# A change to a kernel

A Trainium2 kernel in raw Bass. Each change is traced through the code before it is run; then its result is given, and at the end why.

## The inputs

From the reference program:

~~~python
D_MODEL = 1024
BATCH = 1
SEQ = 256
DEPTH = 1
D_MIX = D_MODEL
ATTN_HEAD_DIM = 64
ATTN_HEADS = (D_MIX // 2) // ATTN_HEAD_DIM
ATTN_KV_HEADS = 2
ATTN_WIDTH = ATTN_HEADS * ATTN_HEAD_DIM
ATTN_KV_WIDTH = ATTN_KV_HEADS * ATTN_HEAD_DIM
WINDOW = 128
BLOCK = 128
ROPE_THETA = 10000.0
GLA_HEADS = 4
GLA_WIDTH = D_MIX - ATTN_WIDTH
GLA_DV = GLA_WIDTH // GLA_HEADS
GLA_DK = GLA_DV // 2
GLA_QK_WIDTH = GLA_HEADS * GLA_DK
GLA_GATE_RANK = 16
GLA_GATE_TAU = 16.0
GLA_CHUNK = 64
D_FF = 2816
PLE_DIM = 256
EPS = 1e-6
IN_SIZES = (ATTN_WIDTH, ATTN_KV_WIDTH, ATTN_KV_WIDTH,
            GLA_QK_WIDTH, GLA_QK_WIDTH, GLA_WIDTH, GLA_GATE_RANK, GLA_WIDTH)
D_IN = sum(IN_SIZES)
DEPTH_2 = 2
N_AB_LAYERS = (DEPTH_2 + 1) // 2
N_C_LAYERS = DEPTH_2 // 2
M_HEADS = 4
M_QK_DIM = 64
M_V_DIM = 128
M_CHUNK = 64
GATE_SOFTCAP = 15.0
G_HEADS = 4
G_K_DIM = 128
G_V_DIM = 128
G_CHUNK = 64
SHORT_CONV = 4
C_HEADS = 8
C_K_DIM = D_MODEL // C_HEADS
C_V_DIM = D_MODEL // C_HEADS
C_CHUNK = 32
def setup_inputs(seed=0):
    out = dict(first_inputs(seed))
    for name, value in second_inputs(seed + 1).items():
        if name != "x":
            out[name + "_2"] = value
    return out
def setup_inputs(seed=0):
    import zlib
    import numpy as np
    out = dict(_drawn_inputs(seed))
    spreads = {}
    factors = {'q_norm': 6.104,
     'k_norm': 5.215,
     'attn_sinks': 31.34,
     'ple_gate_norm': 3.801,
     'ffn_conv_b_2': 2.739}
    for name, (base, spread) in spreads.items():
        noise = np.random.default_rng([zlib.crc32(name.encode()), seed]).standard_normal(out[name].shape)
        drawn = base * np.exp(spread * noise) if base else spread * noise
        out[name] = __import__('jax').numpy.asarray(drawn.astype(out[name].dtype))
    for name, factor in factors.items():
        out[name] = (out[name] * factor).astype(out[name].dtype)
    return out
~~~

## The kernel

This version passes the check below. Parts that the changes do not touch are left out, as marked.

~~~python
from contextlib import ExitStack
import numpy as np
import concourse.bass as bass
from concourse import mybir
F32 = mybir.dt.float32
F32R = mybir.dt.float32r
U32 = mybir.dt.uint32
ALU = mybir.AluOpType
ACT = mybir.ActivationFunctionType
AX_X = mybir.AxisListType.X
P = 128
SEQ = 256
NT = SEQ // P
D = 1024
KC = D // P
# ... lines 16 to 19 left out
BANK = 512
RING = 6
# ... lines 22 to 49 left out
class Steps:
# ... lines 51 to 53 left out
    def sem(self, name):
        if name not in self.sems:
            self.sems[name] = self.ctx.enter_context(self.nc.semaphore(name))
        return self.sems[name]
    def did(self, engine, name):
        assert name not in self.made, name
        self.count[engine] = self.count.get(engine, 0) + 1
        self.made[name] = (f"{engine}_done", self.count[engine])
        return self.sem(f"{engine}_done"), 1
    def after(self, name):
        if self.numbered is None:
            return self.sem("pe_done"), 1
        s, n = self.numbered[name]
        return self.sem(s), n
def build(nc, A, out, numbered, stop=None):
    const_at, _ = shape_constants()
    ctx = ExitStack()
    with ctx:
        steps = Steps(nc, ctx, numbered)
        after = steps.after
        def sb(name, shape, dt=F32):
            return ctx.enter_context(nc.sbuf_tensor(name, shape, dt))
        def sem(name):
            return ctx.enter_context(nc.semaphore(name))
# ... lines 78 to 80 left out
        xh = sb("xh", [P, KC, SEQ], F32R)
        xl = sb("xl", [P, KC, SEQ], F32R)
# ... lines 83 to 86 left out
        const = sb("const", [P, A["const"].shape[1]])
# ... lines 88 to 90 left out
        psum = ctx.enter_context(nc.psum_tensor("psum", [P, 8, BANK], F32))
# ... lines 92 to 100 left out
        def bank(b, a=0, n=BANK):
            return psum[:, b, a:a + n]
# ... lines 103 to 107 left out
        cg = arena[:, 2048:4096].rearrange("p (a g c t) -> p a g c t", a=2, g=2, c=2)
        nrm = arena[:, 11776:13824].rearrange("p (t d) -> p t d", t=NT)
        emb = arena[:, 0:2048].rearrange("p (t d) -> p t d", t=NT)
        sgm = arena[:, 2048:4096].rearrange("p (t d) -> p t d", t=NT)
        taps = sb("taps", [P, 2, 4, 2 * FC])
        p_hi, p_lo = sb("p_hi", [P, 2, SEQ], F32R), sb("p_lo", [P, 2, SEQ], F32R)
        rope = arena[:, 11168:11680].rearrange("p (a b n) -> p a b n", a=2, b=2)
        loaded = [sem(f"loaded{n}") for n in range(RING)]
        hi_done = sem("hi_done")
        lo_done = sem("lo_done")
        used = sem("used")
        sg_ready = sem("sg_ready")
        hp_ready = sem("hp_ready")
        hid_turn = sem("hid_turn")
        hid_hi = sem("hid_hi")
        hid_lo = sem("hid_lo")
        conv_mid = sem("conv_mid")
        conv_one = sem("conv_one")
        conv_all = sem("conv_all")
# ... lines 127 to 132 stand in the diff
        out_sem = sem("stored")
        ng = A["norm_gains_2"]
        GAINS = [("ffn0", [A["ffn1_norm"][0]], "first_gain"), ("mix0", [A["mix_norm"][0]], "mix0.n11"),
                 ("ffn1", [A["ffn2_norm"][0]], "ffn1.n11"), ("emb", [A["ple_norm"][0]], "emb.e1"),
                 ("ple", [A["ple_gate_norm"][0]], "ple.n11"),
                 ("ab", [ng[0, 0]], "ab.n11"), ("abh", [A["ab_m_norm_2"][0], A["ab_g_norm_2"][0]], "ab.last"),
                 ("abp", [ng[0, 1]], "abo.p11"),
                 ("ffn2", [ng[0, 2]], "ffn2.n11"), ("ffn2p", [ng[0, 3]], "ffn2.p11"),
                 ("hg", [ng[1, 0]], "hg.n11"), ("hgh", [A["c_norm_2"][0]], "hg.last"), ("hgp", [ng[1, 1]], "hgo.p11"),
                 ("ffn3", [ng[1, 2]], "ffn3.n11"), ("ffn3p", [ng[1, 3]], "ffn3.p11")]
        gain_at, counts = {}, [0, 0]
        for n, (name, parts, last_use) in enumerate(GAINS):
            counts[n % 2] += 16 * len(parts) if n else 0
            gain_at[name] = (n, counts[n % 2])
        def pool_gain(pool, name):
            n, _ = gain_at[name]
            if n >= 2:
                pool.wait_ge(*after(GAINS[n - 2][2]))
# ... lines 151 to 162 left out
        SWIGLU = [(A["ffn1_w_gate"][0], A["ffn1_w_up"][0], A["ffn1_w_down"][0]),
                  (A["ffn2_w_gate"][0], A["ffn2_w_up"][0], A["ffn2_w_down"][0])]
        CONVFF = [(A["ffn_w_up_2"][l][:, 0:F], A["ffn_w_up_2"][l][:, F:2 * F], A["ffn_w_down_2"][l]) for l in range(2)]
        FFN = SWIGLU + CONVFF
# ... lines 167 to 169 left out
            total_slots += slots
        def sp_slot(sp, s, i, shape, parts):
            if not (isinstance(i, int) and s + RING * i < RING):
                sp.wait_ge(lo_done, 2 * (s - RING) + 2 + 2 * RING * i)
            a, b = shape
            view = raw[:, s % RING, 0:a * b].rearrange("p (a b) -> p a b", a=a)
            for where, src in parts:
                dst = view[where] if isinstance(where, tuple) else view[:, where, :]
                sp.dma_start(dst, src).then_inc(loaded[s % RING], 16)
        def sp_gate_up(sp, s, i, n, g, halves=(0, 1)):
            wg, wu, _ = FFN[n]
            for k in halves:
                sp_slot(sp, s + k, i, (4, 512), [
                    ((slice(None), slice(None), slice(256 * j, 256 * j + 256)),
                     w.rearrange("(k p) n -> p k n", p=P)[:, 4 * k:4 * k + 4, bass.ds(g * GROUP, GROUP)])
                    for j, w in enumerate((wg, wu))])
        def sp_down(sp, s, i, n, g):
            wd = FFN[n][2].rearrange("(f p) n -> p f n", p=P)
# ... lines 188 to 201 stand in the diff
                sp_gate_up(sp, s - 2, 0, n, 0)
            else:
                sp_first_slot(sp)
                sp_gate_up(sp, 0, 0, 0, 0, halves=(1,))
            def body(i):
                for half in range(2):
                    sp_gate_up(sp, s + 3 * half, i, n, i * 2 + half + 1)
                    sp_down(sp, s + 3 * half + 2, i, n, i * 2 + half)
            ffn_loop(sp, body)
            s += 3 * (GROUPS - 3)
            for m in (0, 1):
                sp_gate_up(sp, s + 2 * m, 0, n, GROUPS - 2 + m)
            for m in range(3):
                sp_down(sp, s + 4 + m, 0, n, GROUPS - 3 + m)
        def ffn_loop(eng, body):
            body(0)
            with eng.Fori(1, GROUPS // 2 - 1) as i:
                body(i)
# ... lines 220 to 223 left out
        def split_hi(act, p, shape=(4, 512), i=0):
            if p == 0:
                act.wait_ge(first_half_in, 32)
            elif p % 2 == 0 or p == 1:
                act.wait_ge(loaded[(p // 2) % RING], 32 * (p // 2 // RING + 1) + 32 * i)
            if not (isinstance(i, int) and p + 2 * RING * i < RING):
                act.wait_ge(used, p - RING + 1 + 2 * RING * i)
            r, hi, _ = piece_of(p, shape)
            nc.scalar.activation(hi, r, ACT.Copy).then_inc(hi_done, 1)
        def split_lo(dve, p, shape=(4, 512), i=0):
            dve.wait_ge(hi_done, p + 1 + 2 * RING * i)
            r, hi, lo = piece_of(p, shape)
            nc.vector.tensor_tensor(lo, r, hi.bitcast(F32), ALU.subtract).then_inc(lo_done, 1)
        def gate_piece(p):
            r, _, _ = piece_of(p, (8, 16))
            both = whi[:, p % RING, 0:128].rearrange("p (k h n) -> p k h n", k=4, h=2)
            return r.rearrange("p (k n) -> p k n", k=4), both[:, :, 0, :], both[:, :, 1, :]
        def split_gate_hi(act, p, m):
            if m == 0:
                act.wait_ge(loaded[(p // 2) % RING], 32 * (p // 2 // RING + 1))
            act.wait_ge(used, p - RING + 1)
            r, hi, _ = gate_piece(p)
            nc.scalar.activation(hi, r, ACT.Copy).then_inc(hi_done, 1)
        def split_gate_lo(dve, p, m):
            dve.wait_ge(hi_done, p + 1)
            r, hi, lo = gate_piece(p)
            nc.vector.tensor_tensor(lo, r, hi.bitcast(F32), ALU.subtract).then_inc(lo_done, 1)
        def weights(p, a, b):
            return (whi[:, p % RING, 0:a * b].rearrange("p (a b) -> p a b", a=a),
                    wlo[:, p % RING, 0:a * b].rearrange("p (a b) -> p a b", a=a))
        def three(pe_out, sh, sl, mh, ml, start, stop):
            nc.tensor.matmul(pe_out, sh, mh, start=start, stop=False, skip_group_check=True)
            nc.tensor.matmul(pe_out, sh, ml, start=False, stop=False, skip_group_check=True)
            return nc.tensor.matmul(pe_out, sl, mh, start=False, stop=stop, skip_group_check=True)
        def pe_turn(pe, X, t, b, to, tile, ready):
            pe.wait_ge(*after(ready))
            for c in range(4):
                last = nc.tensor.transpose(bank(to, c * P, P), tile[:, t, b * BANK + c * P:b * BANK + c * P + P], ident)
            last.then_inc(*steps.did("pe", f"{X}.T{t}{b}"))
        def turned(t, b, at):
            return (bank(at).rearrange("p (c t) -> p c t", c=4),
                    xh[:, 4 * b:4 * b + 4, t * P:t * P + P], xl[:, 4 * b:4 * b + 4, t * P:t * P + P])
        def act_turn(act, X, t, b, at):
            src, hi, _ = turned(t, b, at)
            act.wait_ge(*after(f"{X}.T{t}{b}"))
            nc.scalar.activation(hi, src, ACT.Copy).then_inc(*steps.did("act", f"{X}.xh{t}{b}"))
        def dve_turn(dve, X, t, b, at):
            src, hi, lo = turned(t, b, at)
            dve.wait_ge(*after(f"{X}.xh{t}{b}"))
            nc.vector.tensor_tensor(lo, src, hi.bitcast(F32), ALU.subtract).then_inc(*steps.did("dve", f"{X}.xl{t}{b}"))
        half_power = few.take(64)
        first_gain_rows = arena[0:KC, 8192:8192 + P]
        first_gain = few.take(KC)
        opening_dump = arena[:, 6144:8192].rearrange("p (t d) -> p t d", t=NT)
        def act_rstds(act, name, r, total, count):
            nc.scalar.activation(r, total, ACT.Ln, scale=1.0 / count, bias=eps_col).then_inc(*steps.did("act", f"{name}.log"))
            act.wait_ge(*after(f"{name}.log"))
            nc.scalar.activation(r, r, ACT.Exp, scale=-0.5).then_inc(*steps.did("act", name))
# ... lines 282 to 296 left out
        def turn_bank(X, t, b):
            return (4 if X == "hg" else 0) + 2 * t + b
# ... lines 299 to 303 left out
        def cut(tile, t, b):
            return tile[:, t, b * BANK:b * BANK + BANK]
# ... lines 306 to 309 left out
        def act_squares(act, src, total, t, b, done, dump=None):
            nc.scalar.activation(cut(nrm, t, b) if dump is None else dump, src, ACT.Square, scale=float(D) ** -0.5, accum_out=total[:, 2 * t + b:2 * t + b + 1])\
                .then_inc(*steps.did("act", done))
        def act_between(act, prev, X):
# ... lines 314 to 323 left out
            def gate(t, b):
                act.wait_ge(*product_ready(prev, t, b))
                nc.scalar.activation(cut(sgm, t, b), bank(2 * t + b), ACT.Sigmoid).then_inc(*steps.did("act", f"ple.g{t}{b}"))
            def squares(t, b):
                wait_h(act, prev, t, b)
                act_squares(act, cut(h, t, b), row_sums(X)[0], t, b, f"{X}.ss{t}{b}",
                            cut(opening_dump, t, b) if X in SCALED_LATE else None)
                if b == 0 and prev != "ple":
                    act_first_half(act, X, "ss", t)
            def turn(t, b):
                act_turn(act, X, t, b, turn_bank(X, t, b))
# ... lines 335 to 359 left out
            elif X in TILE_FIRST:
# ... lines 361 to 369 left out
                first_pieces(split_hi, act, X, (2,))
                if X == "ple":
                    squares(1, 0)
                turn(0, 0)
                if X == "mix0":
                    squares(1, 0)
                turn(0, 1)
                if prev == "ple":
                    gate(1, 1)
                    first_pieces(split_hi, act, X, (3,))
                if X == "ple":
                    squares(1, 1)
                    act_rstd(act, X, "ss", 1)
                    first_pieces(split_hi, act, X, (3,))
# ... lines 384 to 387 left out
                if prev == "ple":
                    squares(1, 0)
                else:
                    first_pieces(split_hi, act, X, (3,))
                squares(1, 1)
# ... lines 393 to 395 left out
            elif X in SCALED_LATE:
                squares(0, 0)
                turn(0, 0)
                squares(0, 1)
                turn(0, 1)
                squares(1, 0)
                first_pieces(split_hi, act, X, (2,))
                squares(1, 1)
                first_pieces(split_hi, act, X, (3,))
                turn(1, 0)
                turn(1, 1)
                for t in range(NT):
                    act_rstd(act, X, "ss", t)
                return
            else:
                squares(0, 0)
                squares(0, 1)
                act_rstd(act, X, "ss", 0)
                squares(1, 0)
                turn(0, 0)
                turn(0, 1)
                squares(1, 1)
                act_rstd(act, X, "ss", 1)
            if X:
                if X in ROWS_FIRST and not post:
                    first_pieces(split_hi, act, X, (2, 3))
                turn(1, 0)
                turn(1, 1)
        def wait_h(eng, prev, t, b):
# ... lines 425 to 485 stand in the diff
            def turn(t, b):
# ... lines 487 to 511 stand in the diff
            nc.scalar.activation(r[:, t:t + 1], total[:, 2 * t:2 * t + 1], ACT.Identity, bias=eps_col)\
                .then_inc(*steps.did("act", f"{part}.{ss}m{t}"))
        def act_rstd(act, part, ss, t):
            total, r = row_sums(part)
            m = r[:, t:t + 1]
            act.wait_ge(*after(f"{part}.{ss}{t}1"))
            act.wait_ge(*after(f"{part}.{ss}m{t}"))
            nc.scalar.activation(m, total[:, 2 * t + 1:2 * t + 2], ACT.Ln, bias=m).then_inc(*steps.did("act", f"{part}.{ss}n{t}"))
            act.wait_ge(*after(f"{part}.{ss}n{t}"))
            nc.scalar.activation(m, m, ACT.Exp, scale=-0.5).then_inc(*steps.did("act", f"{part}.{ss}r{t}"))
        def pool_between(pool, prev, X):
            if prev != "ple":
                return
            total, r = row_sums(X)
            for t in range(NT):
                m = r[:, t:t + 1]
                pool.wait_ge(*after(f"{X}.ss{t}0"))
                nc.gpsimd.tensor_scalar(m, total[:, 2 * t:2 * t + 1], EPS, None, ALU.add).then_inc(*steps.did("pool", f"{X}.ssm{t}"))
# ... lines 530 to 534 left out
        def dve_between(dve, prev, X):
            post = prev in POST
            def product_gain(t, b):
# ... lines 538 to 542 left out
                nc.vector.tensor_tensor(cut(nrm, t, b), bank(2 * t + b), g[:, b * BANK:b * BANK + BANK], ALU.mult)\
                    .then_inc(*steps.did("dve", f"{prev}.p{t}{b}"))
            def gated(t, b):
                dve.wait_ge(*after(f"ple.g{t}{b}"))
                nc.vector.tensor_tensor(cut(sgm, t, b), cut(sgm, t, b), cut(emb, t, b), ALU.mult).then_inc(*steps.did("dve", f"ple.m{t}{b}"))
            def add(t, b):
                hh = cut(h, t, b)
# ... lines 550 to 552 left out
                elif post:
                    dve.wait_ge(*after(f"{prev}.psr{t}"))
                    dve.wait_ge(*after(f"{prev}.p{t}{b}"))
                    last = nc.vector.scalar_tensor_tensor(hh, cut(nrm, t, b), row_sums(prev)[1][:, t:t + 1], hh, ALU.mult, ALU.add)
                else:
# ... lines 558 to 560 left out
                    last = nc.vector.tensor_tensor(hh, hh, cut(sgm, t, b), ALU.add)
                last.then_inc(*steps.did("dve", f"{prev}.h{t}{b}"))
            def normed(t, b):
                g = gain_of(dve, X)[:, b * BANK:b * BANK + BANK]
                if X in SCALED_LATE:
                    dve.wait_ge(*after(f"{prev}.h{t}{b}"))
                    nc.vector.tensor_tensor(cut(nrm, t, b), cut(h, t, b), g, ALU.mult).then_inc(*steps.did("dve", f"{X}.n{t}{b}"))
                    return
                dve.wait_ge(*after(f"{X}.ssr{t}"))
                nc.vector.scalar_tensor_tensor(cut(nrm, t, b), cut(h, t, b), row_sums(X)[1][:, t:t + 1],
                                               g, ALU.mult, ALU.mult)\
                    .then_inc(*steps.did("dve", f"{X}.n{t}{b}"))
            def turn(t, b):
                dve_turn(dve, X, t, b, turn_bank(X, t, b))
# ... lines 575 to 680 left out
        def pe_idle_products(pe, n, to):
            for _ in range(n):
                nc.tensor.matmul(bank(to), zero_r[:, :], hidh[:, 0, :, :], start=True, stop=True, skip_group_check=True)
        def pe_between(pe, X, piece=None):
# ... lines 685 to 690 left out
            if X == "ple":
                pe_turn_second(pe, X)
                pe.wait_ge(*after("ple.xl01"))
# ... lines 694 to 699 left out
            if piece and X not in ROWS_FIRST:
                pe.wait_ge(*after(f"{X}.xl00"))
                piece(0, 0)
                piece(0, 1)
                pe.wait_ge(*after(f"{X}.xl01"))
                piece(0, 2)
            if X in ROWS_FIRST:
                pe_idle_products(pe, IDLE_TURN[X], 6 if X == "hg" else 4)
                pe.wait_ge(*after(f"{X}.xl00"))
                piece(0, 0)
                piece(0, 1)
                if prev in POST:
                    pe.wait_ge(*after(f"{X}.xl01"))
# ... lines 713 to 723 left out
                pe.wait_ge(*after(f"{X}.xl01"))
# ... lines 725 to 754 left out
        def pe_piece(pe, p, hi, lo, start, i=0, tile=None):
            pe.wait_ge(lo_done, p + 1 + 2 * RING * i)
            wh, wl = weights(p, 1, D)
# ... lines 758 to 761 left out
            if tile != 0:
                last.then_inc(used, 1)
        def pe_last_pieces(pe, X, p, parts, split=(), ready={}, turned=False):
# ... lines 765 to 774 left out
            for at, (t, b, n) in enumerate(order):
                if turned and at in (0, 2 * len(parts)):
                    pe.wait_ge(*after(f"{X}.xl{t}1"))
                if n not in waited:
# ... lines 779 to 781 left out
                    pe.wait_ge(lo_done, p + n + 1)
                if (t, b, n) == (1, 1, early):
                    pe_turn_first(pe, following)
                hi, lo = parts[n]
                tok, col = slice(t * P, t * P + P), slice(b * BANK, b * BANK + BANK)
                wh, wl = weights(p + n, 1, D)
                last = three(bank(2 * t + b), hi[:, tok], lo[:, tok], wh[:, 0, col], wl[:, 0, col],
                             start=False, stop=(n == len(parts) - 1))
                if (t, b) == (1, 1):
                    last.then_inc(used, 1)
# ... lines 792 to 799 left out
        def pe_unit(pe, p, rows=(), columns=(), shape=(4, 512), which=(0, 1, 2, 3), tile=None, done=None):
            for k in which:
                pe.wait_ge(lo_done, p + k + 1)
                wh, wl = weights(p + k, shape[0] // 2, shape[1])
# ... lines 804 to 814 left out
                if done and k == which[-1]:
                    last.then_inc(*steps.did("pe", done))
                elif not done and tile != 0:
                    last.then_inc(used, 1)
# ... lines 819 to 827 left out
        def pe_rows_piece(pe, n, t, k):
# ... lines 829 to 831 left out
            pe.wait_ge(lo_done, p + 1)
            wh, wl = weights(p, 2, 512)
# ... lines 834 to 837 left out
            if t == 1:
                last.then_inc(used, 1)
            elif k == 3 and n >= 2:
                last.then_inc(*steps.did("pe", f"{X}.row0"))
        def act_first_row(act, n):
            act.wait_ge(*after(f"ffn{n}.row0"))
            nc.scalar.activation(first_rows[:, 0, :], bank(0), ACT.Copy).then_inc(*steps.did("act", f"ffn{n}.copied0"))
        def dve_first_row(dve, n):
            dve.wait_ge(used, 2 * first_slot[f"ffn{n}"] + 4)
# ... lines 847 to 855 left out
        def pe_gate_up(pe, n, g, q, p, i, after_piece={}):
            if not isinstance(g, int) or n * GROUPS + g >= 2:
                pe.wait_ge(hid_lo, g + n * GROUPS - 1)
            for k in range(4):
                if isinstance(g, int) and g == 0 and k % 2 == 0:
                    wait_turned(pe, f"ffn{n}", k // 2)
                pe.wait_ge(lo_done, p + k + 1 + 2 * RING * i)
                wh, wl = weights(p + k, 2, 512)
# ... lines 864 to 877 left out
                last.then_inc(used, 1)
# ... lines 879 to 922 left out
        def act_hidden(act, n, g, q, p, i, last_piece=None):
# ... lines 924 to 927 left out
            else:
                act.wait_ge(used, p + 2 * RING * i - (0 if first else 2))
# ... lines 930 to 952 left out
        def dve_hidden(dve, n, g, q, i):
# ... lines 954 to 966 left out
            for j in range(2):
                count = 2 * g + 2 * (G0 - 2 * GROUPS) + j + 1
                dve.wait_ge(conv_mid, count)
                for k, done in ((1, conv_one), (0, conv_all)):
# ... lines 971 to 978 left out
                    last.then_inc(done, 1)
# ... lines 980 to 982 left out
        def act_hid_hi(act, n, g, q, p, i):
# ... lines 984 to 987 left out
            if not (isinstance(g, int) and g < 2):
                act.wait_ge(used, p - 6 + 2 * RING * i)
            nc.scalar.activation(hidh[:, q], hidden_columns(q) if n < 2 else hp[:, q], ACT.Copy).then_inc(hid_hi, 1)
# ... lines 991 to 1069 left out
        def first_pieces(split, eng, st, which):
            for k in which if st in stages else ():
                if st in ("ple", "ab"):
                    if st == "ple":
                        split(eng, 2 * first_slot["emb"] + k, (2, D))
                    elif k < 4:
                        split(eng, 2 * first_slot["ab"] + k, (4, 512))
                    else:
                        (split_gate_hi if split is split_hi else split_gate_lo)(eng, 2 * first_slot["ab"] + k, k - 4)
                else:
                    split(eng, 2 * first_slot[st] + k)
# ... lines 1081 to 1136 left out
        def pe_g_k(pe, which):
# ... lines 1138 to 1140 left out
            for k in which:
                pe.wait_ge(lo_done, p + k + 1)
                wh, wl, rank = rank_weights(p + k)
                for kk in range(2):
# ... lines 1145 to 1149 left out
                    nc.tensor.matmul(psum[0:32, 6, 0:256], rank[:, kk, :], xh[:, kc, :], start=(kc == 0), stop=False,
                                     skip_group_check=True)
                    last = nc.tensor.matmul(psum[0:32, 6, 0:256], rank[:, kk, :], xl[:, kc, :], start=False,
                                            stop=(kc == KC - 1), skip_group_check=True)
                last.then_inc(used, 1)
        def rank_weights(p):
            hi = whi[:, p % RING, 0:576].rearrange("p (k n) -> p k n", k=2)
# ... lines 1157 to 1162 left out
        def split_rank_hi(act, p):
            if p % 2 == 0:
                act.wait_ge(loaded[(p // 2) % RING], 32 * (p // 2 // RING + 1))
            act.wait_ge(used, p - RING + 1)
            hi = whi[:, p % RING, 0:576].rearrange("p (k n) -> p k n", k=2)[:, :, 0:272]
            nc.scalar.activation(hi, rank_raw(p), ACT.Copy).then_inc(hi_done, 1)
        def split_rank_lo(dve, p):
            dve.wait_ge(hi_done, p + 1)
            r, (wh, wl, rank) = rank_raw(p), rank_weights(p)
            nc.vector.tensor_tensor(rank[:, :, 16:32], r[:, :, 256:272], rank[:, :, 0:16].bitcast(F32), ALU.subtract)
            nc.vector.tensor_tensor(wl, r[:, :, 0:256], wh.bitcast(F32), ALU.subtract).then_inc(lo_done, 1)
# ... lines 1174 to 1176 left out
        A_PARTS = {"q": (8, slice(0, 8), psum[:, 0:2, :], qn, qr, arena[:, 6784:7808], "a.sq"),
                   "k": (2, slice(8, 10), psum[:, 2:4, 0:128], kn, kr, tmp[:, 0:256], "a.v")}
        def pool_rope(pool):
            pool.wait_ge(params, PARAMS)
            for n, g in enumerate(("q_norm", "k_norm")):
                c, s_ = (rope[:, n, m, :].rearrange("p (t d) -> p t d", t=NT) for m in range(2))
                lo, hi = slice(0, 32), slice(32, 64)
# ... lines 1184 to 1188 left out
        def act_a_q_squares(act):
            act.wait_ge(used, piece_at("mix0", 1))
            nc.scalar.activation(sq_rows[:, :, 0:512], psum[:, 0:2, :], ACT.Square).then_inc(*steps.did("act", "a.sq"))
        def act_a_k_squares(act):
            act.wait_ge(*after("a.kv"))
            nc.scalar.activation(sq_rows[:, :, 512:640], psum[:, 2:4, 0:128], ACT.Square).then_inc(*steps.did("act", "a.sk"))
            nc.scalar.activation(av, psum[:, 2:4, 128:256], ACT.Copy).then_inc(*steps.did("act", "a.v"))
# ... lines 1196 to 1205 left out
        def dve_a_rope(dve, name):
            heads, _, src, n, o, t_, ready = A_PARTS[name]
# ... lines 1208 to 1211 left out
            lo, hi = slice(0, 32), slice(32, 64)
# ... lines 1213 to 1215 left out
            nc.vector.tensor_tensor(t_[:, :, :, lo], src[:, :, :, hi], over(s_[:, :, lo]), ALU.mult).then_inc(*steps.did("dve", f"a.{name}l"))
            nc.vector.tensor_tensor(t_[:, :, :, hi], src[:, :, :, lo], over(s_[:, :, hi]), ALU.mult).then_inc(*steps.did("dve", f"a.{name}h"))
            dve.wait_ge(*after(f"a.{name}h"))
            nc.vector.tensor_tensor(o, n, t_, ALU.add).then_inc(*steps.did("dve", f"a.{name}o"))
        def dve_a_scale(dve, name):
            heads, at, _, _, o, _, _ = A_PARTS[name]
# ... lines 1222 to 1231 left out
        def pe_a_turn(pe):
# ... lines 1233 to 1241 left out
            last.then_inc(*steps.did("pe", "a.T"))
        def act_a_turned(act):
            act.wait_ge(*after("a.T"))
            nc.scalar.activation(rows(qT), psum[:, 0:2, :], ACT.Copy).then_inc(*steps.did("act", "a.qT"))
        def dve_a_turned(dve):
            dve.wait_ge(*after("a.T"))
# ... lines 1248 to 1264 left out
        def dve_a_softmax(dve, tiles):
            sink = spread["attn_sinks"].rearrange("p (i q) -> p q i", q=2)
            for t, (scores, mask, banks, width) in enumerate(((s0, cst("own"), [[0], [1]], P),
# ... lines 1268 to 1286 left out
                nc.vector.tensor_tensor(by_head(a_exs), sink, by_head(a_max), ALU.subtract).then_inc(*steps.did("dve", f"a.sm{t}"))
# ... lines 1288 to 1336 left out
        def dve_a_out(dve):
            dve.wait_ge(*after("a.O"))
            for t in range(NT):
                heads = lambda a: a.rearrange("p (i q d) -> p q i d", q=2, d=64)
                nc.vector.tensor_tensor(heads(mix[:, t, 0:512]), heads(bank(t)),
                                        a_den[:, 8 * t:8 * t + 8].rearrange("p (q i) -> p q i", q=2).unsqueeze(3)
                                        .broadcast_to([P, 2, 4, 64]), ALU.mult).then_inc(*steps.did("dve", f"a.mix{t}"))
# ... lines 1344 to 1356 left out
        def act_g_q(act):
            act.wait_ge(used, piece_at("mix0", 2))
            nc.scalar.activation(gq, bank(4), ACT.Copy, scale=0.125).then_inc(*steps.did("act", "g.q"))
        def dve_g_k(dve):
            dve.wait_ge(used, piece_at("mix0", 3))
# ... lines 1362 to 1366 left out
        def act_g_v(act):
            act.wait_ge(used, piece_at("mix0", 4))
            act.wait_ge(*after("a.T"))
            for t, b in ((0, 3), (1, 7)):
                nc.scalar.activation(gv[:, t, :], bank(b), ACT.Copy).then_inc(*steps.did("act", f"g.v{t}"))
# ... lines 1372 to 1374 left out
        def pe_g_alpha(pe):
            pe.wait_ge(*after("g.rT"))
            for c in range(2):
                last = nc.tensor.matmul(bank(6, c * 256, 256), gate_up[:, c * P:c * P + P], glrT, start=(c == 0), stop=True,
                                        skip_group_check=True)
# ... lines 1380 to 1385 left out
        def act_g_alpha(act):
# ... lines 1387 to 1389 left out
            nc.scalar.activation(lt, lt, ACT.Exp, scale=-1.0).then_inc(*steps.did("act", "g.exp"))
            act.wait_ge(*after("g.exp"))
            nc.scalar.activation(lt, lt, ACT.Ln, bias=1.0).then_inc(*steps.did("act", "g.ln"))
        def dve_g_log(dve):
            dve.wait_ge(*after("g.ln"))
            nc.vector.scalar_tensor_tensor(la, la, 0.0, lt, ALU.min, ALU.subtract).then_inc(*steps.did("dve", "g.la"))
# ... lines 1396 to 1414 left out
        def dve_level_l(dve, X, n, half, q, k, e, l, ready=()):
# ... lines 1416 to 1427 left out
        ALL_LEVELS = [P] + LEVELS
# ... lines 1429 to 1453 left out
        def pe_g_levels(pe):
            for s in range(1, len(G_ORDER)):
# ... lines 1456 to 1459 left out
                if s in (3, 4, 5, 6):
                    k, t = divmod(s - 3, 2)
                    pe.wait_ge(*after(f"mix0o.xl{t}0"))
                    pe_out(pe, "mix0o", k, tile=t)
            pe_out(pe, "mix0o", 2, tile=0)
        def dve_g_put(dve, s):
# ... lines 1466 to 1478 left out
            half = ALL_LEVELS[n]
# ... lines 1480 to 1510 left out
        def act_g_gate(act):
            act.wait_ge(used, piece_at("mix0o", 0))
# ... lines 1513 to 1670 left out
        def pe_turn_p(pe):
# ... lines 1672 to 1675 left out
            last.then_inc(*steps.did("pe", "emb.T"))
        def act_turn_p(act):
            act.wait_ge(*after("emb.T"))
            nc.scalar.activation(p_hi[:, :, :], bank(6).rearrange("p (c t) -> p c t", c=2), ACT.Copy).then_inc(*steps.did("act", "emb.xh"))
        def dve_turn_p(dve):
            dve.wait_ge(*after("emb.xh"))
            nc.vector.tensor_tensor(p_lo[:, :, :], bank(6).rearrange("p (c t) -> p c t", c=2), p_hi[:, :, :].bitcast(F32), ALU.subtract)\
                .then_inc(*steps.did("dve", "emb.xl"))
        def pe_ple(pe):
            pe.wait_ge(*after("emb.xl"))
            p = 2 * first_slot["emb"]
            for c in range(2):
                pe.wait_ge(lo_done, p + c + 1)
                wh, wl = weights(p + c, 1, D)
# ... lines 1690 to 1693 left out
                last.then_inc(used, 1)
# ... lines 1695 to 1698 left out
        def act_ple(act):
            total = emb_sums[0]
            act.wait_ge(used, 2 * first_slot["ple"])
# ... lines 1702 to 1713 left out
        def dve_ple(dve):
            _, r = emb_sums
# ... lines 1716 to 1762 left out
        def act_conv_first(act, name):
            act.wait_ge(used, ab_p[name] + 4)
            b = conv_banks(name)
            for c in range(4):
                last = nc.scalar.activation(Y[name][:, c * 256:c * 256 + 256], bank(b[c // 2], (c % 2) * 256, 256), ACT.Identity,
                                            scale=conv_tap(name, 3, c))
# ... lines 1769 to 1782 left out
        def pe_ab_first(pe):
            def piece(t, k):
                pe_unit(pe, ab_p["mv"], rows=[(0, 512, [bank(0), bank(1)], (True, True))], which=(k,), tile=t)
            pe_between(pe, "ab", piece)
            for m in range(2):
                pe.wait_ge(lo_done, ab_p["small"] + m + 1)
                for kk in range(4):
# ... lines 1790 to 1792 left out
                    last = nc.tensor.matmul(psum[0:32, 7, 0:256], both, xl[:, kc, :], start=False, stop=(kc == KC - 1),
                                            skip_group_check=True)
                last.then_inc(used, 1)
# ... lines 1796 to 1801 left out
            last.then_inc(*steps.did("pe", "gate.T"))
            pe_unit(pe, ab_p["mqk"], columns=columns, which=(1, 2, 3))
        gate_cols = arena[0:32, 4096:4352]
        def act_gate_cols(act):
            act.wait_ge(used, ab_p["small"] + 2)
            nc.scalar.activation(gate_cols, psum[0:32, 7, 0:256], ACT.Copy).then_inc(*steps.did("act", "gate.cols"))
        def dve_gates(dve):
            dve.wait_ge(*after("gate.T"))
# ... lines 1810 to 1815 left out
        def act_gates(act):
            act.wait_ge(*after("gate.b"))
            nc.scalar.activation(by_t(gth), by_t(gz)[:, :, 0:8], ACT.Tanh, scale=1.0 / 15.0).then_inc(*steps.did("act", "gate.th"))
# ... lines 1819 to 1822 left out
            nc.scalar.activation(e[:, :, 4:8], e[:, :, 4:8], ACT.Exp, scale=-1.0).then_inc(*steps.did("act", "gate.ea"))
            nc.scalar.activation(e[:, :, 0:4], by_t(gcap)[:, :, 4:8], ACT.Exp, scale=-1.0).then_inc(*steps.did("act", "gate.ef"))
            nc.scalar.activation(e[:, :, 8:12], by_t(gz)[:, :, 12:16], ACT.Exp, scale=-1.0).then_inc(*steps.did("act", "gate.eb"))
# ... lines 1826 to 1832 left out
        def dve_gate_logs(dve):
# ... lines 1834 to 1836 left out
            nc.vector.scalar_tensor_tensor(l[:, :, 4:8], by_t(gz)[:, :, 8:12], 0.0, e[:, :, 4:8], ALU.max, ALU.add)\
                .then_inc(*steps.did("dve", "gate.sp"))
            dve.wait_ge(*after("gate.sp"))
# ... lines 1840 to 1876 left out
        def dve_delta_exponents(dve):
# ... lines 1878 to 1884 left out
            nc.vector.tensor_tensor(glast, glast, c[:, 0, 4:8], ALU.subtract).then_inc(*steps.did("dve", "dlast"))
# ... lines 1886 to 1904 left out
        def dve_m_v(dve):
            dve.wait_ge(used, ab_p["mv"] + 4)
# ... lines 1907 to 1978 left out
        def dve_row_scale(dve, name, dst, r, ready, done):
# ... lines 1980 to 1982 left out
            nc.vector.tensor_tensor(heads4(dst), psum[:, b:b + 2, :].rearrange("p t (k d) -> p t k d", k=4), spread_heads(r), ALU.mult)\
                .then_inc(*steps.did("dve", done))
# ... lines 1985 to 2060 left out
        def act_delta_start(act):
            act.wait_ge(*after("dN.T"))
            src = psum[:, 0:2, :].rearrange("p t (k n) -> p (t k) n", k=4)
            top, low = halves
# ... lines 2065 to 2073 left out
        def pe_delta_level(pe, n, part):
            top, low = halves
# ... lines 2076 to 2123 left out
        def dve_delta_level(dve, n, between=lambda: None):
            four = lambda a: a.rearrange("p (k n) -> p k n", k=4)
            half = lambda a, t: a[:, t * 512:t * 512 + 512]
            twice = lambda a, t: half(a, t).rearrange("p (k j n) -> p k j n", k=4, j=2)
            both = lambda a: four(a).unsqueeze(2).broadcast_to([P, 4, 2, HALF])
            top, low = halves
# ... lines 2130 to 2516 left out
        def dve_h_put(dve, g):
# ... lines 2518 to 2528 left out
            half = ALL_LEVELS[n] if n < len(ALL_LEVELS) else 0
# ... lines 2530 to 2778 left out
        def _(sp):
# ... lines 2780 to 2794 left out
        def _(pool):
# ... lines 2796 to 2830 left out
        def _(act):
# ... lines 2832 to 2847 left out
        def _(dve):
# ... lines 2849 to 2866 left out
        def _(pe):
# ... lines 2868 to 2880 left out
def kernel(**inputs):
# ... lines 2882 to 2887 left out
    def program(numbered):
        nc = _bacc.Bacc("TRN2", target_bir_lowering=False, num_devices=1)
        A = {name[3:]: nc.dram_tensor(name, a.shape, _mybir.dt.from_np(a.dtype), kind="ExternalInput").ap()
# ... lines 2891 to 2893 left out
    _, numbering = program(None)
    nc, _ = program(numbering)
    r = _run(nc, [arrays], core_ids=[0])
    return r.results[0]["out_0"]
~~~

## The check

Each version is built for the chip and then run in the instruction-level simulator with its race detector on. The run must end, and the outputs must be finite and agree with the reference within bounds. A version can fail by a data race, a semaphore race, a deadlock, NaN or inf, wrong values, a read of memory that it has not written, or a refusal by the build. The simulator fills memory that was never written with NaN and refuses most reads of bytes that still belong to an earlier tile.

## Change 1, to the kernel above

~~~diff
--- before.py
+++ after.py
@@ -127,6 +127,7 @@
         params = sem("params")
         p_in = sem("p_in")
         x_in = [sem(f"x_in{t}") for t in range(NT)]
+        x_half_in = [sem(f"x_half_in{t}") for t in range(NT)]
         gains_in = [sem(f"gain_in{n}") for n in range(2)]
         first_gain_in = sem("first_gain_in")
         first_half_in = sem("first_half_in")
@@ -188,14 +189,18 @@
             sp_slot(sp, s, i, (2, D), [(slice(c, c + 1), wd[:, bass.ds(g * 2 + c, 1), :]) for c in range(2)])
         def sp_first_slot(sp):
             view = raw[:, 0, :].rearrange("p (k n) -> p k n", k=4)
-            sp_x(sp, 0)
-            for k, done in ((0, first_half_in), (2, loaded[0])):
+            def half(k, done):
                 for j, w in enumerate(FFN[0][0:2]):
                     sp.dma_start(view[:, k:k + 2, 256 * j:256 * j + 256],
                                  w.rearrange("(k p) n -> p k n", p=P)[:, k:k + 2, 0:GROUP]).then_inc(done, 16)
-            sp_x(sp, 1)
-        def sp_x(sp, t):
-            sp.dma_start(h[:, t, :], A["x"][0, t * P:t * P + P, :]).then_inc(x_in[t], 16)
+            sp_x(sp, 0, 0, x_half_in[0])
+            half(0, first_half_in)
+            sp_x(sp, 1, 0, x_half_in[1])
+            half(2, loaded[0])
+            sp_x(sp, 0, 1, x_in[0])
+            sp_x(sp, 1, 1, x_in[1])
+        def sp_x(sp, t, b, done):
+            sp.dma_start(cut(h, t, b), A["x"][0, t * P:t * P + P, b * BANK:b * BANK + BANK]).then_inc(done, 16)
         def sp_ffn(sp, n):
             s = first_slot[f"ffn{n}"] + 2
             if n:
@@ -425,61 +430,62 @@
             eng.wait_ge(*after(f"{prev}.h{t}{b}"))
         def act_opening(act):
             X = "ffn0"
-            def high(t, b):
-                act.wait_ge(*after(f"{X}.n{t}{b}"))
-                _, hi, _ = turned(t, b, 0)
-                nc.scalar.activation(hi, first_columns(t, b), ACT.Copy).then_inc(*steps.did("act", f"{X}.xh{t}{b}"))
+            def high(t):
+                act.wait_ge(*after(f"{X}.T{t}1"))
+                act.wait_ge(*after("first_gain"))
+                turns, hi, _ = turned(t, 1, turn_bank(X, t, 1))
+                for c in range(4):
+                    nc.scalar.activation(hi[:, c], turns[:, c], ACT.Identity, scale=first_gain[:, 4 + c:5 + c])\
+                        .then_inc(*steps.did("act", f"{X}.xh{t}1{c}"))
             def squares(t, b):
-                if b == 0:
-                    act.wait_ge(x_in[t], 16)
+                act.wait_ge((x_half_in, x_in)[b][t], 16)
                 act_squares(act, cut(h, t, b), row_sums(X)[0], t, b, f"{X}.ss{t}{b}", cut(opening_dump, t, b))
-            high(0, 0)
             first_pieces(split_hi, act, X, (0, 1))
-            high(0, 1)
-            squares(0, 0)
-            first_pieces(split_hi, act, X, (2,))
-            squares(0, 1)
-            high(1, 0)
-            high(1, 1)
-            first_pieces(split_hi, act, X, (3,))
-            squares(1, 0)
-            squares(1, 1)
+            high(0)
+            high(1)
+            first_pieces(split_hi, act, X, (2, 3))
+            for t in range(NT):
+                squares(t, 0)
+                squares(t, 1)
             for t in range(NT):
                 act_first_half(act, X, "ss", t)
                 act_rstd(act, X, "ss", t)
-        def first_columns(t, b):
-            return cut(nrm, t, b).rearrange("p (c t) -> p c t", c=4)
         def dve_opening(dve):
             X = "ffn0"
-            def scaled(t, b):
-                dve.wait_ge(*after(f"{X}.T{t}{b}"))
-                nc.vector.tensor_tensor(first_columns(t, b), bank(turn_bank(X, t, b)).rearrange("p (c t) -> p c t", c=4),
-                                        first_gain[:, 4 * b:4 * b + 4].unsqueeze(2).broadcast_to([P, 4, P]), ALU.mult)\
-                    .then_inc(*steps.did("dve", f"{X}.n{t}{b}"))
-            def low(t, b):
-                dve.wait_ge(*after(f"{X}.xh{t}{b}"))
-                _, hi, lo = turned(t, b, 0)
-                nc.vector.tensor_tensor(lo, first_columns(t, b), hi.bitcast(F32), ALU.subtract)\
-                    .then_inc(*steps.did("dve", f"{X}.xl{t}{b}"))
+            def high(t):
+                dve.wait_ge(*after(f"{X}.T{t}0"))
+                turns, hi, _ = turned(t, 0, turn_bank(X, t, 0))
+                nc.vector.tensor_tensor(hi, turns, first_gain[:, 0:4].unsqueeze(2).broadcast_to([P, 4, P]), ALU.mult)\
+                    .then_inc(*steps.did("dve", f"{X}.xh{t}0"))
+                dve.wait_ge(*after(f"{X}.xh{t}0"))
+            def low(t, b, chunks):
+                turns, hi, lo = turned(t, b, turn_bank(X, t, b))
+                for c in chunks:
+                    if b == 1:
+                        dve.wait_ge(*after(f"{X}.xh{t}1{c}"))
+                    g = first_gain[:, 4 * b + c:4 * b + c + 1]
+                    nc.vector.scalar_tensor_tensor(lo[:, c], turns[:, c], g, hi[:, c].bitcast(F32), ALU.mult, ALU.subtract)\
+                        .then_inc(*steps.did("dve", f"{X}.xl{t}{b}{c}"))
             dve.wait_ge(*after("first_gain.T"))
             nc.vector.tensor_copy(first_gain, bank(6, 0, KC)).then_inc(*steps.did("dve", "first_gain"))
             dve.wait_ge(*after("first_gain"))
-            scaled(0, 0)
-            scaled(0, 1)
-            low(0, 0)
-            first_pieces(split_lo, dve, X, (0, 1))
-            low(0, 1)
-            scaled(1, 0)
-            scaled(1, 1)
-            low(1, 0)
+            high(0)
+            low(0, 0, (0, 1))
+            first_pieces(split_lo, dve, X, (0,))
+            high(1)
+            low(1, 0, (0, 1))
+            low(0, 0, (2, 3))
+            first_pieces(split_lo, dve, X, (1,))
+            low(1, 0, (2, 3))
+            low(0, 1, range(4))
             first_pieces(split_lo, dve, X, (2,))
-            low(1, 1)
+            low(1, 1, range(4))
             first_pieces(split_lo, dve, X, (3,))
         def pe_opening(pe, piece):
             X = "ffn0"
             pe.wait_ge(*after("zero_r"))
             pe.wait_ge(*after("hid_zero"))
-            pe_idle_products(pe, 6, 4)
+            pe_idle_products(pe, 4, 4)
             pe.wait_ge(first_gain_in, 16)
             pe.wait_ge(*after("ident"))
             nc.tensor.transpose(bank(6, 0, KC), first_gain_rows, ident[0:KC, 0:KC]).then_inc(*steps.did("pe", "first_gain.T"))
@@ -487,25 +493,41 @@
                 for c in range(4):
                     last = nc.tensor.transpose(bank(turn_bank(X, t, b), c * P, P), h[:, t, b * BANK + c * P:b * BANK + c * P + P], ident)
                 last.then_inc(*steps.did("pe", f"{X}.T{t}{b}"))
-            pe.wait_ge(x_in[0], 16)
+            wh, wl = weights(0, 2, 512)
+            def product(t, x, w, kk, start=False):
+                return nc.tensor.matmul(bank(4 + t), x[:, kk, t * P:t * P + P], w[:, kk, :], start=start, stop=False,
+                                        skip_group_check=True)
+            pe.wait_ge(x_half_in[0], 16)
             turn(0, 0)
-            turn(0, 1)
-            pe_idle_products(pe, 4, 4)
-            pe.wait_ge(*after(f"{X}.xl00"))
-            piece(0, 0)
-            pe.wait_ge(x_in[1], 16)
+            pe_idle_products(pe, 2, 5)
+            pe.wait_ge(*after(f"{X}.xh00"))
+            pe.wait_ge(hi_done, 1)
+            product(0, xh, wh, 0, True)
+            product(0, xh, wh, 1)
+            for kk in range(2):
+                pe.wait_ge(*after(f"{X}.xl00{kk}"))
+                product(0, xl, wh, kk)
+            pe.wait_ge(x_half_in[1], 16)
             turn(1, 0)
-            turn(1, 1)
-            piece(0, 1)
-            pe.wait_ge(*after(f"{X}.xl10"))
-            piece(1, 0)
-            piece(1, 1)
-            pe.wait_ge(*after(f"{X}.xl01"))
-            piece(0, 2)
-            pe.wait_ge(*after(f"{X}.xl11"))
-            piece(1, 2)
-            piece(0, 3)
-            piece(1, 3)
+            pe.wait_ge(lo_done, 1)
+            product(0, xh, wl, 0)
+            product(0, xh, wl, 1)
+            pe.wait_ge(*after(f"{X}.xh10"))
+            for kk in range(2):
+                product(1, xh, wh, kk, kk == 0)
+                product(1, xh, wl, kk)
+            for kk in range(2):
+                pe.wait_ge(*after(f"{X}.xl10{kk}"))
+                last = product(1, xl, wh, kk)
+            last.then_inc(used, 1)
+            for t in range(NT):
+                pe.wait_ge(x_in[t], 16)
+                turn(t, 1)
+            for k in range(1, 4):
+                for t in range(NT):
+                    for c in (2 * k, 2 * k + 1):
+                        pe.wait_ge(*after(f"{X}.xl{t}{c // 4}{c % 4}"))
+                    piece(t, k)
         def act_first_half(act, part, ss, t):
             total, r = row_sums(part)
             act.wait_ge(*after(f"{part}.{ss}{t}0"))
~~~

### Trace

1. Hunks, in order.
- 127: new semaphores `x_half_in[0..1]`.
- 188: the load of `x` is cut into four [128, 512] DMAs. Half 0 of tile t raises `x_half_in[t]` and half 1 raises `x_in[t]`. They are interleaved with the two `FFN[0]` first-slot loads.
- 425, ACT: `high(t)` reads PSUM bank 2t+1 in four chunks and writes `xh[:, 4:8]`. The squares move to the end.
- 425, DVE: `high(t)` writes `xh[:, 0:4]` from bank 2t. `low` writes `xl` chunk by chunk from PSUM. The `nrm` staging and the names `ffn0.n..` go.
- 425/487, PE: idle products go to banks 4 and 5. Piece 0 is written out as `product` into bank 4+t. Pieces 1 to 3 follow, each with chunk waits.

2. Loads. `half(0, first_half_in)` issues two DMAs, 32 in total, and `split_hi` at p=0 waits 32. `half(2, loaded[0])` also gives 32, and p=1 waits 32. Each `x_half_in[t]` and `x_in[t]` has one DMA, and every wait on it is for the full 16. The Trainium skill states that only the full increment means that all data landed, and these waits ask for that. `turn(t, 0)` reads columns 0 to 511 after `x_half_in[t]`; `turn(t, 1)` reads 512 to 1023 after `x_in[t]`. `squares(t, b)` picks the matching semaphore by `(x_half_in, x_in)[b][t]`. No half is read before its own DMA.

3. Do the shapes and operands of the new writes hold? `turned(t, b, at)` gives a bank as [128, 4, 128] and `xh[:, 4b:4b+4, tP:tP+P]`. DVE `high` multiplies by `first_gain[:, 0:4]` broadcast to [128, 4, 128]. ACT chunk c uses the scale `first_gain[:, 4+c:5+c]`, a [128, 1] fp32 operand. DVE `low` takes one tensor from PSUM (`turns[:, c]`) and one from SBUF (`hi[:, c]`), with a pointer scalar in SBUF. Only one tensor input is in PSUM, which the engine permits. The formula is turns·g − hi, the residual wanted. `hi` for b=0 now comes from DVE into an F32R tile; the Trainium skill does not say how that output rounds. `tensor_tensor` already writes F32R for the low parts, so the form builds.

4. Piece 0 by hand. For t=0: xh·wh at kk 0 (start) and 1; xl·wh at 0 and 1; xh·wl at 0 and 1. That makes the three products for both chunks. For t=1: kk=0 does xh·wh with start=True, then xh·wl; kk=1 does both without start; then xl·wh for both. Bank 4 had idle products, and the first real one has start=True. Bank 5 likewise: `pe_idle_products(pe, 2, 5)` precedes the start at t=1. Stale sums are cleared in each.

5. Weights. The t=0 products wait `hi_done` 1 before `wh` and `lo_done` 1 before `wl`. The t=1 products come later on the same queue. `last.then_inc(used, 1)` stands on the last t=1 product, once. Pieces 1 to 3 add one each at t=1, so `used` reaches 4 as before. The body of `pe_rows_piece` that names its bank and start flag is left out, so the match with bank 4+t is not shown.

6. Chunk waits. k=1 gives c=2,3, names `xl{t}02`, `xl{t}03`. k=2 gives c=4,5, names `xl{t}10`, `xl{t}11`. k=3 gives `xl{t}12`, `xl{t}13`. All are made by `low`. Piece 0 waits `xl{t}00` and `xl{t}01`. `wait_turned(pe, "ffn0", ...)` could want the old names `ffn0.xl{t}{b}`, but its body is left out, so nothing is concluded.

7. Is there a cycle? PE waits `xh00`, `hi_done` 1, `xl000` and `xl001`; DVE gives these after T00. PE then turns (1,0), and DVE, past `split_lo` 0 (which needs `hi_done` 1), makes `xh10`, `xl100` and `xl101`. PE goes on to T01 and T11. ACT has done split 0 and 1, runs `high(0)` and `high(1)`, then splits 2 and 3. DVE `split_lo` 1 needs `hi_done` 2, raised before `high(0)`. `split_lo` 2 needs `hi_done` 3, raised after T11, which needs nothing later from DVE. No cycle exists.

8. Same-engine reads on DVE: `high(t)` waits for its own `xh{t}0` before `low` reads `hi`, and `first_gain` is waited for after its copy. ACT reads `first_gain` behind `after("first_gain")`. Those read-after-write pairs are covered.

9. PSUM access by two engines at once. For b=0, PE writes bank 2t, its increment gates DVE, and only DVE reads that bank. The b=1 banks differ. ACT issues:
`for c in range(4): nc.scalar.activation(hi[:, c], turns[:, c], ...).then_inc(... f"{X}.xh{t}1{c}")`
DVE issues, for each c:
`dve.wait_ge(*after(f"{X}.xh{t}1{c}"))`, then reads `turns[:, c]`.
Take t=0, bank 1. After ACT finishes chunk 0, DVE may read columns 0 to 127 of bank 1 while ACT reads columns 128 to 255 of the same bank. What holds ACT chunk 1 back from DVE chunk 0? ACT has no wait inside the loop. What holds DVE back from ACT chunk 1? Its wait names only chunk 0. Nothing orders the pair, on all 128 partitions. Chunk 1 against ACT chunk 2 and chunk 2 against ACT chunk 3 repeat it.

10. Does the disjointness of the columns help? The Trainium skill's PSUM page says any two of the engines on one bank × quadrant collide, ScalarE read with VectorE read included, disjoint columns included. The hazard is by bank, not by address.

11. Can the times meet? PE reaches T01 soon after `xl101`, or later when `x_in[0]` lands. DVE has `low(0,0,(2,3))`, one split and `low(1,0,(2,3))` in between, then sits at `xh010`. If DVE is already waiting there, it starts chunk 0 exactly as ACT starts chunk 1. The late half-1 DMA makes that plausible, and no wait excludes it.

12. The removed code had no such pair: ACT `high` read `first_columns`, SBUF staging in `nrm`, and only DVE read the turn banks. `act_turn`/`dve_turn` use one whole-bank ACT read, after which DVE waits for it. `A_PARTS` even names "a.v" as the readiness mark for k, the last ACT read of banks 2 and 3. The chunked handover lacks that whole-bank separation.

13. Remaining: after the last piece, bank reuse is safe. PE has waited for every `xl{t}{b}{c}`, and each b=1 name follows the matching ACT read. `opening_dump` and the row sums keep their places behind ACT order and the existing waits.

14. Weighing. Data order, counts, names made and start flags close in the printed lines. The open fault is the unordered ACT and DVE reads of bank 1, met first at t=0, chunk 0 against chunk 1. The remaining doubt is whether the checker counts two reads of a bank and whether a left-out line wants an old name. The forecast is a PSUM bank conflict reported as a race.

Verdict before the run: it fails with a data race (chance of passing: 36 in 100).

### Result

The version failed with a data race.

~~~text
PsumBankConflict: PSUM bank conflict (core 0): DVE READ(psum) and the earlier Activation READ(psum) both use PSUM bank 1, partitions 0-31, and nothing orders them: the earlier instruction is Activation instruction #7 and engine DVE is only synchronized with Activation instructions through #4.
Prior Instruction I-951 : ACT Activation out=[dt.float32r@xh_set+1792:[[2048, 128], [1, 128]]] in=[dt.float32@psum_set+896:[[4096, 128], [1, 128]], 0, dt.float32@small_set+71:[[1280, 128], [1, 1]], 0] func=ActivationFunctionType.Identity  update:S[act_done]++1
Current Instruction I-2955 : DVE TensorScalarPtr wait:S[act_done]>=1 out=[dt.float32r@xl_set+1024:[[2048, 128], [1, 128]]] in=[dt.float32@psum_set+512:[[4096, 128], [1, 128]], dt.float32@small_set+68:[[1280, 128], [1, 1]], dt.float32@xh_set+1024:[[2048, 128], [1, 128]]] op0=AluOpType.mult reverse0=False op1=AluOpType.subtract reverse1=False apply_transpose=False is_tensor_scalar_addr=False is_scalar_tensor_tensor=True is_tensor_tensor_scan=False negate_second_output=False  update:S[dve_done]++1
~~~

## Trying a fix

Step 9 found it. The DVE read at 512 is chunk 0 of bank 1; Activation #7 reads 896, its chunk 3, while DVE is synchronized only through #4. The `xh{t}1{c}` wait must become chunk 3's.

~~~diff
--- before.py
+++ after.py
@@ -463,5 +463,5 @@
                 for c in chunks:
                     if b == 1:
-                        dve.wait_ge(*after(f"{X}.xh{t}1{c}"))
+                        dve.wait_ge(*after(f"{X}.xh{t}13"))
                     g = first_gain[:, 4 * b + c:4 * b + c + 1]
                     nc.vector.scalar_tensor_tensor(lo[:, c], turns[:, c], g, hi[:, c].bitcast(F32), ALU.mult, ALU.subtract)\
~~~

`high(t)` on ACT raises `xh{t}13` after its last read of bank 2t+1, so no DVE read of that bank can precede it. The wait adds no cycle: ACT needs only T01, T11 and `first_gain` there, and none of them needs a b=1 residual. The b=0 banks are read by DVE alone. What remains is a second fault behind the first, perhaps in left-out lines that relied on the old order of squares or staging. Chance of passing: 84 in 100.

The patched version passed the check.

The run confirms that this check reports no conflict in bank 1 or bank 3 and that nothing hidden behind the first one fails; the patched version was not run on a chip. The patch cures the fault. It gives up the overlap of DVE's b=1 residuals with ACT's later chunks of the same bank, and keeps the chunked ACT writes, DVE residuals and PE waits. "must become chunk 3's" is too strong: one chunk 3 wait before the loop would also do.

## Why change 1 failed

The deciding rule is the one that step 10 takes from the PSUM page: two engines may not access one bank × quadrant at once, reads against reads and disjoint columns included. A chip is exposed too: the page measured ScalarE-read with VectorE-read collisions as wrong data and status 1004. Whether this kernel's timing meets one is not run.

Before the change, ACT's `high` read `first_columns` in SBUF, and DVE was the opening turn banks' only reader.

The trace in hindsight. Step 9 decided it, with step 10 supplying the bank rule. Step 14's "met first at t=0, chunk 0 against chunk 1" has the bank and t right, but it did not foresee the reported pair, DVE chunk 0 against ACT chunk 3. Step 14 is false where it says that the start flags close in the printed lines: for pieces 1 to 3 they stand in left-out lines of `pe_rows_piece`, as step 5 says. Step 9's list of pairs was also short, since DVE chunk 0 is unordered with ACT chunks 1, 2 and 3. Step 7 is false where it says that DVE gives all that PE waits for: `hi_done` 1 comes from ACT's `split_hi`. Its conclusion of no cycle is not affected.

The result settles step 14's doubt whether the checker counts two reads. The patched version settles, for this check, the left-out `wait_turned` and `pe_rows_piece` bodies of steps 5 and 6 and the F32R output in step 3. The trace named no second fault.

To carry over. When a PSUM handover between two engines is cut into chunks, check that every access of one engine to a bank × quadrant is ordered, one way or the other, against every access of the other engine to it, even if both only read and their columns are disjoint. A wait for the first engine's last access to the bank is one way to get this.
